# A change to a kernel

A Trainium2 kernel in raw Bass. Each change is traced through the code before it is run; then its result is given, and at the end why.

## The inputs

From the reference program:

~~~python
D_MODEL = 1024
BATCH = 1
SEQ = 1024
DEPTH = 2
GRID_W = 64
CTX_LEN = 256
MLA_HEADS = 8
MLA_NOPE = 64
MLA_ROPE = 32
MLA_V = 64
MLA_QK = MLA_NOPE + MLA_ROPE
MLA_WIDTH = MLA_HEADS * MLA_V
Q_RANK = 256
KV_RANK = 128
SC_WIDTH = 256
SC_K = 3
CF_WIDTH = 256
CF_K = 31
D_MIX = MLA_WIDTH + SC_WIDTH + CF_WIDTH
IN_SPLITS = (Q_RANK, KV_RANK, MLA_ROPE, MLA_WIDTH, SC_WIDTH, SC_WIDTH, SC_WIDTH, SC_WIDTH, 2 * CF_WIDTH, CF_WIDTH)
D_IN = Q_RANK + KV_RANK + MLA_ROPE + MLA_WIDTH + 4 * SC_WIDTH + 3 * CF_WIDTH
ROPE_THETA = 10000.0
Q_BLOCK = 128
EPS = 1e-6
LN_EPS = 1e-5
DEPTH_2 = 1
N_BRANCH = 3
BRANCH_WIDTH = 512
SSM_HEADS = 8
SSM_HEAD_DIM = 64
SSM_INNER = 512
SSM_GROUPS = 2
SSM_STATE = 128
SSM_CONV = 4
SSD_CHUNK = 128
SSM_XBC = SSM_INNER + 2 * SSM_GROUPS * SSM_STATE
SB_HEADS = 4
SB_HEAD_DIM = 128
SB_INNER = 512
SB_BLOCK = 128
GDN_HEADS = 4
GDN_HEAD_DIM = 128
GDN_INNER = 512
GDN_CONV = 4
GDN_CHUNK = 64
MOE_GROUPS = 4
EXPERTS_PER_GROUP = 8
N_EXPERTS = 32
def setup_inputs(seed=0):
    out = dict(first_inputs(seed))
    for name, value in second_inputs(seed + 1).items():
        if name != "x":
            out[name + "_2"] = value
    return out
def setup_inputs(seed=0):
    import zlib
    import numpy as np
    out = dict(_drawn_inputs(seed))
    spreads = {}
    factors = {'ctx': 4.997,
     'q_norm_w': 8.0,
     'kv_norm_w': 8.0,
     'q_head_norm_w': 8.0,
     'k_head_norm_w': 8.0,
     'cf_conv_b': 7.451,
     'cf_ln_w': 8.0,
     'cf_ln_b': 8.0,
     'cf_pw_b': 7.261,
     'b_ada_2': 3.131,
     'norm_mix_2': 8.0,
     'norm_ffn_2': 6.846,
     'ssm_conv_b_2': 33.77,
     'ssm_d_2': 64.0,
     'ssm_norm_2': 8.0,
     'sb_q_norm_2': 8.0,
     'sb_k_norm_2': 8.0,
     'gdn_a_log_2': 2.676,
     'gdn_norm_2': 8.0,
     'b_group_2': 25.211,
     'b_router_2': 8.0}
    for name, (base, spread) in spreads.items():
        noise = np.random.default_rng([zlib.crc32(name.encode()), seed]).standard_normal(out[name].shape)
        drawn = base * np.exp(spread * noise) if base else spread * noise
        out[name] = jnp.asarray(drawn.astype(out[name].dtype))
    for name, factor in factors.items():
        out[name] = (out[name] * factor).astype(out[name].dtype)
    return out
~~~

## The kernel

This version passes the check below. Parts that the changes do not touch are left out, as marked.

~~~python
from contextlib import ExitStack, contextmanager
import numpy as np
import concourse.bass as bass
from concourse import mybir
ALU = mybir.AluOpType
ACT = mybir.ActivationFunctionType
AX = mybir.AxisListType
F32 = mybir.dt.float32
F32R = mybir.dt.float32r
P = 128
D = 1024
DK = D // P
SEQ = 1024
# ... lines 14 to 18 left out
HEADS, NOPE, ROPE, VD = 8, 64, 32, 64
# ... lines 20 to 66 left out
def vector_rows(a):
# ... lines 68 to 72 left out
    def add_turned(name, tile, ap):
        row = tiles[tile]
        add(name, tile, ap, QK)
        half = ROPE // 2
# ... lines 77 to 107 left out
def opening(nc, k, a):
    rows, tiles = vector_rows(a)
    k.at = {name: (tile, row) for name, tile, row, _, _, _, _ in rows}
# ... lines 111 to 116 left out
    with ExitStack() as es, stage(nc, names) as s, nc.Block() as block:
        def sb(n, shape, dt=F32):
            return es.enter_context(sbuf(nc, n, shape, dt))
# ... lines 120 to 128 left out
        bank = [es.enter_context(psum(nc, f"open_ps{i}", [P, 512], F32)) for i in range(4)]
# ... lines 130 to 168 left out
        def _(pe):
# ... lines 170 to 172 left out
            def add_up(b):
                wd = blocks[b][1]
# ... lines 175 to 216 left out
        def _(act):
# ... lines 218 to 221 left out
            def square(b):
                t0, wd, _ = blocks[b]
# ... lines 224 to 256 left out
        def _(dve):
            def add_squares(b):
                wd = blocks[b][1]
# ... lines 260 to 300 left out
            def take_rest(b):
                t0, wd, which = blocks[b]
                for j in range(DK):
                    dve.wait_ge(s.rounded, b * DK + j + 1)
                    nc.vector.scalar_tensor_tensor(k.h_r[:, j, t0:t0 + wd], k.h[:, j, t0:t0 + wd], mod[:, j, which:which + 1],
                                                   k.x_r[:, j, t0:t0 + wd].bitcast(F32), ALU.add, ALU.subtract).then_inc(s.rest, 1)
# ... lines 307 to 354 left out
def split_matmul(nc, out, lhs, rhs, start, stop, **kw):
    nc.tensor.matmul(out, lhs[1], rhs[0], start=start, stop=False, **kw)
    nc.tensor.matmul(out, lhs[0], rhs[1], start=False, stop=False, **kw)
    return nc.tensor.matmul(out, lhs[0], rhs[0], start=False, stop=stop, **kw)
# ... lines 359 to 362 left out
def split_gemm(nc, k, name, parts, blocks, extra=None):
# ... lines 364 to 367 left out
    with ExitStack() as es, stage(nc, names) as s, nc.Block() as block:
        w, rest = es.enter_context(sbuf_views(nc, f"{name}_w", [P, 2, DK, P]))
# ... lines 370 to 444 left out
def finish_modulation(nc, k, acc, bias, n_chunks, conds, dst):
    tile, row = k.at[bias]
    with stage(nc, "summed biased") as s, nc.Block() as block, psum(nc, "ahead_ps", [P, 512], F32) as ps:
# ... lines 448 to 453 left out
        def _(dve):
            dve.wait_ge(s.summed, 1)
            for i in range(2):
                at = min(i, conds - 1) * n_chunks
# ... lines 458 to 469 left out
def rms_modulate(nc, k, blocks, factor, mod, shift_at, kept=None):
    src, dst = k.x, k.h
    names = "kept0 kept1 kept2 squared summed logged root_ready scaled shifted rounded rest"
    with ExitStack() as es, stage(nc, names) as s, nc.Block() as block:
# ... lines 474 to 524 left out
        def _(dve):
            def take_rest(i):
                t0, w, which = blocks[i]
                for j in range(DK):
                    dve.wait_ge(s.rounded, i * DK + j + 1)
                    nc.vector.scalar_tensor_tensor(k.h_r[:, j, t0:t0 + w], dst[:, j, t0:t0 + w],
                                                   mod[:, shift_at + j, which:which + 1],
                                                   k.x_r[:, j, t0:t0 + w].bitcast(F32), ALU.add, ALU.subtract)\
                        .then_inc(s.rest, 1)
# ... lines 534 to 579 left out
def conv_branches(nc, k, l, w_in, cf_pw, blocks, u, sc):
# ... lines 581 to 587 left out
    with ExitStack() as es:
# ... lines 589 to 619 left out
        def to_chunks(buf, first, func):
            def evac(p, c, b, ps, slot):
                t0, w, _ = blocks[b]
                at = 2 * p + (first + c)
# ... lines 624 to 634 left out
            def sb(n, shape):
                return es2.enter_context(sbuf(nc, n, shape, F32))
# ... lines 637 to 722 left out
def attention_weights(nc, k, a, l, es):
# ... lines 724 to 728 left out
    def loads(sp):
        w_uq = a.w_uq[l].rearrange("(k p) (h n) -> p k h n", p=P, h=HEADS)
        half = ROPE // 2
# ... lines 732 to 799 left out
def attention(nc, k, a, l, last, cq, ckv, kr, heads, ahead, to_clear):
# ... lines 801 to 825 left out
    def at_x(name, cols, at, dtype=F32):
# ... lines 827 to 836 left out
    whole, hi, rest = {"q": qt, "k": kt}, {"q": q_hi, "k": k_hi}, {"q": q_rest, "k": k_rest}
# ... lines 838 to 842 left out
    with ExitStack() as es, stage(nc, names) as s, nc.Block() as block:
        def sb(n, shape, dt=F32):
            return es.enter_context(sbuf(nc, n, shape, dt))
# ... lines 846 to 855 left out
        S = [es.enter_context(psum(nc, f"scores{i}", [P, 512], F32)) for i in range(2)]
# ... lines 857 to 1111 left out
        def _(dve):
# ... lines 1113 to 1139 left out
            def take_rest(g, i):
                kind, t0, w = made[i]
                t = slice(t0, t0 + w)
                dve.wait_ge(s.hi_made, upto(g, i))
                nc.vector.tensor_tensor(rest[kind][g % 2][0:QK, t], whole[kind][g % 2][0:QK, t],
                                        hi[kind][g % 2][0:QK, t].bitcast(F32), ALU.subtract).then_inc(s.rest_made, 1)
# ... lines 1146 to 1229 left out
def project_residual(nc, k, name, w, src, src_r, blocks, mod, gate_at, kept, squares=False):
# ... lines 1231 to 1236 left out
    with ExitStack() as es, stage(nc, FIRST + "w_in0 w_in1 x_in0 x_in1 split rounded rest products added squared summed") as s, nc.Block() as block:
        wt, rest = es.enter_context(sbuf_views(nc, f"{name}_w", [P, 2, DK, P]))
# ... lines 1239 to 1308 left out
        def _(dve):
# ... lines 1310 to 1318 left out
            for b, (t0, w_, _) in enumerate(blocks):
                here = slice(t0 - first, t0 - first + w_)
                for j in range(DK):
# ... lines 1322 to 1325 left out
                    nc.vector.tensor_tensor(src_r[:, j, here], src[:, j, here], k.h_r[:, j, here].bitcast(F32), ALU.subtract)\
                        .then_inc(s.rest, 1)
# ... lines 1328 to 1388 left out
SMALL = DECAYS + GDN_HEADS
IDENT, UPTO, BEFORE, NEG_AFTER, NEG_FROM, NEG_ONES, LEVEL0 = range(7)
LEVELS = 7
SUB = 32
# ... lines 1393 to 1397 left out
def conv_gemm(nc, k, name, w_in, first, convs, wt, bias, more, activated=False):
# ... lines 1399 to 1403 left out
    with ExitStack() as es:
        ring = es.enter_context(sbuf(nc, f"{name}_ring", [P, 2, 2, SEQ], F32))
        def evac(p, c, b, ps, slot):
            return nc.scalar.activation(ring[:, slot, c, b * 512:(b + 1) * 512], ps, ACT.Copy)
        def before(act, s, g):
            act.wait_ge(s.conv_steps, g * steps + steps)
        parts, at = [], 0
# ... lines 1411 to 1414 left out
        def convolve(block, s, walk, prime):
            @block.vector
            def _(dve):
                prime(dve, s.conv_steps, 2 * steps)
                def pair(g, slot, part, p, turn):
                    if len(part) < 5:
                        return
                    buf, chunk0, at = part[4]
# ... lines 1423 to 1453 left out
def small_projections(nc, k, a):
    w_in = a.w_in_2[0].rearrange("(k p) n -> p k n", p=P)
    names = "loaded rounded rest wide_made wide_kept products x_step act_step"
    with ExitStack() as es, stage(nc, names) as s, nc.Block() as block:
        def sb(n, shape):
            return es.enter_context(sbuf(nc, n, shape, F32))
        w = sb("small_w", [P, DK, SMALL])
        w_hi, w_rest = (es.enter_context(sbuf(nc, n, [P, DK, SMALL], F32R)) for n in ("small_hi", "small_rest"))
# ... lines 1462 to 1479 left out
        def _(pe):
            pe.wait_ge(s.rest, 1)
# ... lines 1482 to 1491 left out
        def _(dve):
# ... lines 1493 to 1495 left out
            nc.vector.tensor_tensor(w_rest[:, :, :], w[:, :, :], w_hi[:, :, :].bitcast(F32), ALU.subtract).then_inc(s.rest, 1)
# ... lines 1497 to 1506 left out
        def _(act):
            step = Chain(act, s.act_step)
            act.wait_ge(s.loaded, 6 * 16)
            nc.scalar.activation(w_hi[:, :, :], w[:, :, :], ACT.Copy).then_inc(s.rounded, 1)
            for b in range(2):
                act.wait_ge(s.wide_made, b + 1)
                nc.scalar.activation(wide[:, b * 512:(b + 1) * 512], wide_ps[b][0:SMALL, :], ACT.Copy).then_inc(s.wide_kept, 1)
# ... lines 1514 to 1519 left out
def delta_prepare(nc, k, v, d):
# ... lines 1521 to 1524 left out
    with ExitStack() as es, stage(nc, names) as s, nc.Block() as block:
        def sb(n, shape):
            return es.enter_context(sbuf(nc, n, shape, F32))
# ... lines 1528 to 1600 left out
        def _(act):
# ... lines 1602 to 1604 left out
            nc.scalar.activation(gcol[:, :, :], cols, ACT.Copy).then_inc(s.cols_step, 1)
            nc.scalar.activation(egc[:, :, :], cols, ACT.Exp).then_inc(s.cols_step, 1)
            for c in range(NT2):
# ... lines 1608 to 1615 left out
                nc.scalar.activation(k.y[:, H:2 * H, here(c)], kt[:, :, :], ACT.Copy).then_inc(s.k_kept, 1)
        @block.vector
        def _(dve):
# ... lines 1619 to 1626 left out
            def differences(c):
# ... lines 1628 to 1632 left out
                nc.vector.tensor_tensor(x, g_row[:, :, :], over_tokens(gcol[:, c, :], H, P), ALU.subtract).then_inc(s.g_read, 1)
# ... lines 1634 to 1669 left out
def invert_blocks(nc, d):
    def program(block, s, walk, prime):
# ... lines 1672 to 1686 left out
        def _(sp):
            sp.wait_ge(s.inverse_step, 3 + 2 * (SUB - 1) + 1)
            with nc.allow_non_contiguous_dma("the 32 by 32 blocks of the diagonal"):
                for image, src in ((d.image0, d.lower), (d.image1, d.upper)):
                    whole = image.rearrange("n (s t) -> n s t", t=P)
                    for b in range(P // SUB):
                        at = slice(b * SUB, (b + 1) * SUB)
                        n = GDN_HEADS * NT2
                        sp.dma_start(whole[:, at, at], src[b * n:(b + 1) * n, :, :]).then_inc(s.images_out, 16)
            sp.wait_ge(s.images_out, 2 * (P // SUB) * 16)
    return program
def delta_chunks(nc, k, v, d):
# ... lines 1699 to 1702 left out
    with ExitStack() as es, stage(nc, names) as s, nc.Block() as block:
# ... lines 1704 to 1728 left out
        def _(pe):
# ... lines 1730 to 1737 left out
            def corrections32(c):
# ... lines 1739 to 1743 left out
                m.then_inc(s.d_made, 1)
                for h in heads:
                    m = nc.tensor.matmul(d1_ps[:, h, :], ys[:, h, :], x1[c % 2][:, h, :], start=True, stop=True)
                m.then_inc(s.d_made, 1)
# ... lines 1748 to 1753 left out
            def corrections64(c):
# ... lines 1755 to 1758 left out
                m.then_inc(s.d_made, 1)
# ... lines 1760 to 1815 left out
        def _(act):
            def keep(n):
                act.wait_ge(s.y_made, n + 1)
                if n:
                    act.wait_ge(s.d_made, 3 * (n // 2) + 2 * (n % 2))
                nc.scalar.activation(ys[:, :, :], y_ps[:, :, :], ACT.Copy).then_inc(s.ys_kept, 1)
            def keep_w(c):
# ... lines 1823 to 1825 left out
                nc.scalar.activation(wt[:, :, :], w_ps[:, :, :], ACT.Copy, scale=-1.0).then_inc(s.wt_kept, 1)
# ... lines 1827 to 1829 left out
            for c in range(NT2):
# ... lines 1831 to 1836 left out
                nc.scalar.activation(vn[:, :, :], v_ps[c % 2][:, :, :], ACT.Copy).then_inc(s.vn_kept, 1)
# ... lines 1838 to 1840 left out
                nc.scalar.activation(v[:, :, here(c)], o_ps[:, :, :], ACT.Copy).then_inc(s.o_kept, 1)
# ... lines 1842 to 1844 left out
        def _(dve):
# ... lines 1846 to 1861 left out
            def correct32(c):
                dve.wait_ge(s.d_made, 3 * c + 1)
                x = x0[c % 2][:, :, :]
                nc.vector.tensor_tensor(x, x, d0_ps[:, :, :], ALU.subtract).then_inc(s.x0_step, 1)
                correct_t(c, 2, 0)
            def correct_t(c, n, done):
                dve.wait_ge(s.d_made, 3 * c + n)
# ... lines 1869 to 1871 left out
                nc.vector.tensor_tensor(x, x, d1_ps[:, :, :], ALU.subtract).then_inc(s.x1_step, 1)
# ... lines 1873 to 1915 left out
            def sb(n, shape):
                return es2.enter_context(sbuf(nc, n, shape, F32))
# ... lines 1918 to 1933 left out
def stick_breaking(nc, k, a):
# ... lines 1935 to 1940 left out
    PIECES = [(0, 0), (1, 0), (0, 1), (1, 1)]
# ... lines 1942 to 1959 left out
    with ExitStack() as es, stage(nc, names) as s, nc.Block() as block:
        def sb(n, shape, dt=F32):
            return es.enter_context(sbuf(nc, n, shape, dt))
# ... lines 1963 to 1971 left out
        bank = [es.enter_context(psum(nc, f"sbb{i}", [P, 512], F32)) for i in range(8)]
# ... lines 1973 to 1983 left out
        def w_rest(x):
            return k.x_r[:, :, x * P:(x + 1) * P]
        def w_hi(x):
# ... lines 1987 to 2007 left out
        def _(pool):
            for h in range(H):
                for x in range(2):
                    pool.wait_ge(w_in_sem[x], 16 * (h + 1))
                    nc.gpsimd.tensor_tensor(w_hi(x), w_raw(x), all_ones(k), ALU.mult).then_inc(s.split, 1)
                    pool.wait_ge(s.split, 4 * h + 2 * x + 1)
                    nc.gpsimd.tensor_tensor(w_rest(x), w_raw(x), w_hi(x).bitcast(F32), ALU.subtract).then_inc(s.split, 1)
# ... lines 2015 to 2104 left out
        def _(act):
            nc.scalar.preload_act_table_set(LN_EXP)
            for j in range(DK):
                act.wait_ge(v_in[j % 4], 16 * (j // 4 + 1))
                nc.scalar.activation(v_hi(j), v_raw(j), ACT.Copy).then_inc(s.v_rounded, 1)
            nc.scalar.activation(ident_r[:, :], k.ident, ACT.Copy).then_inc(s.rounded, 1)
            act.wait_ge(s.mask_in, 16)
            nc.scalar.activation(mask_r[:, :], mask[:, 1, :], ACT.Copy).then_inc(s.rounded, 1)
            nc.scalar.activation(from_r[:, :], k.mats[:, NEG_FROM, :], ACT.Copy).then_inc(s.rounded, 1)
            for t in range(NT2):
                act.wait_ge(s.v_made, t + 1)
                nc.scalar.activation(vt[:, t, :], bank[t][:, :], ACT.Copy).then_inc(s.v_kept, 1)
# ... lines 2117 to 2139 left out
            def keep(n):
                h, qb, _ = items[n]
                act.wait_ge(s.weighed, n + 1)
                nc.scalar.activation(k.y[:, 4 + h, qb * 512:(qb + 1) * 512], out_bank[qb][:, :], ACT.Copy).then_inc(s.o_kept, 1)
# ... lines 2144 to 2168 left out
        def _(dve):
            nc.vector.tensor_scalar(qs[:, :], col(k, "sb_q"), float(P) ** -0.5, None, ALU.mult).then_inc(s.scaled, 1)
            for j in range(DK):
                dve.wait_ge(s.v_rounded, j + 1)
                nc.vector.tensor_tensor(v_rest(j), v_raw(j), v_hi(j).bitcast(F32), ALU.subtract).then_inc(s.v_rest, 1)
# ... lines 2174 to 2218 left out
def state_space(nc, k, a):
# ... lines 2220 to 2222 left out
    with ExitStack() as es:
        def sb(n, shape, dt=F32):
            return es.enter_context(sbuf(nc, n, shape, dt))
# ... lines 2226 to 2230 left out
        def activate(first, last):
            def before(act, s, g):
# ... lines 2233 to 2252 left out
        with stage(nc, names) as s, nc.Block() as block, ExitStack() as es2:
# ... lines 2254 to 2261 left out
            def normed_part(i, c):
                half, g = norms[i]
                return k.y[:, 2 * g + c, half * 512:(half + 1) * 512]
            @block.sync
            def _(sp):
                d = a.ssm_d_2[0].rearrange("(c two) -> two c", two=2)
                for half in range(2):
                    with nc.allow_non_contiguous_dma("eight numbers"):
                        sp.dma_start(dcol[half * HD:(half + 1) * HD, :], d[half].partition_broadcast(HD)).then_inc(s.d_in, 16)
# ... lines 2271 to 2294 left out
            def _(pe):
# ... lines 2296 to 2335 left out
                for c in range(NC):
# ... lines 2337 to 2355 left out
                    for h in range(H):
                        j, half = divmod(h, 2)
# ... lines 2358 to 2365 left out
            def _(act):
                nc.scalar.preload_act_table_set(LN_EXP)
                nc.scalar.activation(ident_r[:, :], k.ident, ACT.Copy).then_inc(s.rounded, 1)
                nc.scalar.activation(after_r[:, :], k.mats[:, NEG_AFTER, :], ACT.Copy).then_inc(s.rounded, 1)
                act.wait_ge(s.col_made, 1)
                nc.scalar.activation(nacol[:, :, :], s_ps[:, :, 0:NC], ACT.Copy, scale=-1.0).then_inc(s.col_kept, 1)
                act.wait_ge(s.col_kept, 1)
                def weights(c):
                    act.wait_ge(s.rows_made, c + 1)
                    if c >= 2:
                        act.wait_ge(s.y_made, c - 1)
                    nc.scalar.activation(dec[:, c, :].unsqueeze(2), rows[:, :, P - 1:P], ACT.Exp)
                    for i in range(2):
                        nc.scalar.activation(ea[c % 2][:, 4 * i:4 * i + 4, :], rows[:, 4 * i:4 * i + 4, :], ACT.Exp)\
                            .then_inc(s.ea_made, 1)
                    if c < NC - 1:
                        act.wait_ge(s.pair_made, c + 1)
                        if c >= 2:
                            act.wait_ge(s.s_made, c - 1)
                        nc.scalar.activation(bt[c % 2][:, :, :], bc_ps[c % 2][:, 0:G, :], ACT.Copy).then_inc(s.bt_kept, 1)
                    act.wait_ge(s.masked, c + 1)
                    for h in range(H):
                        m = nc.scalar.activation(seg[c % 2][:, h, :], rows[:, h, :], ACT.Exp, bias=nacol[:, c, h:h + 1])
                    m.then_inc(s.seg_made, 1)
                def square(i):
                    half, g = norms[i]
# ... lines 2392 to 2420 left out
            def _(dve):
# ... lines 2422 to 2462 left out
                def norm(i):
                    half, g = norms[i]
# ... lines 2465 to 2485 left out
def merge(nc, k, a, dst):
    w_in = a.w_in_2[0].rearrange("(k p) n -> p k n", p=P)
    w_br = a.w_branch_2[0].rearrange("i (k p) n -> p i k n", p=P)
    BK, NB = 4, 3
    names = FIRST + "gw_in0 gw_in1 split y_rounded y_rest products sigmoided multiplied summed"
    with ExitStack() as es, stage(nc, names) as s, nc.Block() as block:
        w, rest = es.enter_context(sbuf_views(nc, "merge_w", [P, 2, DK + BK, P]))
# ... lines 2493 to 2514 left out
        def _(sp):
            sp.sem_inc(s.products, 8)
            for i in range(NB):
                def turn(m):
# ... lines 2519 to 2529 left out
        def _(pool):
            for i in range(NB):
                def turn(m):
                    for u in range(2):
# ... lines 2534 to 2541 left out
                        nc.gpsimd.tensor_tensor(rest[:, u, here, :], w[:, u, here, :], hi[:, u, here, :].bitcast(F32),
                                                ALU.subtract).then_inc(s.split, 1)
                turns(pool, i, turn)
        @block.tensor
        def _(pe):
            for i in range(NB):
                def turn(m):
# ... lines 2549 to 2571 left out
        def _(act):
            for i in range(NB):
                if i:
                    act.wait_ge(s.products, 8 + 32 * i)
                for n in range(2 * BK):
                    if i == 0 and n >= BK:
                        round_first(nc, act, s, hi[:, 0, 0:DK, :], w[:, 0, 0:DK, :], n - BK)
                    nc.scalar.activation(y_hi(n), y_half(k.y, i, n), ACT.Copy).then_inc(s.y_rounded, 1)
                def turn(m):
# ... lines 2581 to 2588 left out
        def _(dve):
            dve.sem_inc(s.multiplied, 4)
            dve.sem_inc(s.summed, 1)
            for i in range(NB):
# ... lines 2593 to 2598 left out
                def turn(m):
# ... lines 2600 to 2614 left out
N_GROUPS, PER_GROUP = 4, 8
N_EXPERTS = N_GROUPS * PER_GROUP
ROUTES = N_GROUPS + N_EXPERTS
FF = 512
FK = FF // P
# ... lines 2620 to 2625 left out
def route(nc, k, a, r, mod, shift_at, scale_at):
# ... lines 2627 to 2630 left out
    with ExitStack() as es, stage(nc, names) as s, nc.Block() as block:
        def sb(n, shape, dt=F32):
            return es.enter_context(sbuf(nc, n, shape, dt))
# ... lines 2634 to 2654 left out
        both = sb("both", [P, T + 1, N_EXPERTS])
# ... lines 2656 to 2668 left out
        S = [es.enter_context(psum(nc, f"sums_ps{i}", [P, 512], F32)) for i in range(2)]
# ... lines 2670 to 2747 left out
        def _(act):
            nc.scalar.preload_act_table_set(LN_EXP)
            for b in range(2):
                act.wait_ge(s.summed, b + 1)
                nc.scalar.activation(lns[b][:, :], S[b][:, :], ACT.Ln, bias=k.eps, scale=1.0 / D).then_inc(s.logged, 1)
# ... lines 2753 to 2755 left out
            nc.scalar.activation(token_root[:, :], token_ps, ACT.Ln, bias=k.eps, scale=1.0 / D).then_inc(s.token_logged, 1)
            act.wait_ge(s.token_logged, 1)
            nc.scalar.activation(token_root[:, :], token_root[:, :], ACT.Exp, scale=-0.5).then_inc(s.token_root, 1)
            for b, (t0, n, _) in enumerate(X_BLOCKS):
# ... lines 2760 to 2764 left out
                nc.scalar.activation(raw[:, b, :], L[b][:, :], ACT.Copy).then_inc(s.logits_kept, 1)
# ... lines 2766 to 2778 left out
        def _(dve):
# ... lines 2780 to 2831 left out
            V.tensor_tensor(ge[:, :, :], lg[:, :, 0:G], spread(gm, G), ALU.subtract).then_inc(s.onehot_ready, 1)
            V.tensor_tensor(dm[:, :], m2[:, :], m1[:, :], ALU.subtract).then_inc(s.onehot_ready, 1)
            dve.wait_ge(s.ranks_made, 1)
            experts_iota = iotas[:, IOTA_BLOCK:IOTA_BLOCK + N_EXPERTS]
            step(V.tensor_tensor(more[:, :, :], cnt_ps.unsqueeze(2).broadcast_to([P, N_EXPERTS, 7]),
                                 row(IOTA_FULL + 1, 7, True, N_EXPERTS), ALU.is_gt))
            step(V.tensor_reduce(nb[:, :], more[:, :, :], AX.X, ALU.add))
            step(V.tensor_tensor_scan(bend[:, :], one[:, :], nb[:, :], 0.0, ALU.mult, ALU.add))
            step(V.tensor_tensor(nb[:, :], bend[:, :], nb[:, :], ALU.subtract))
            step(V.tensor_tensor(nb[:, :], nb[:, :], experts_iota, ALU.subtract))
            step(V.tensor_scalar(nb[:, :], nb[:, :], float(N_EXPERTS - 1), float(P), ALU.add, ALU.mult))
            step(V.scalar_tensor_tensor(pos[:, :, :], rank_ps[:, 0:T, :], float(P) - 0.5,
                                        nb[:, :].unsqueeze(1).broadcast_to([P, T, N_EXPERTS]), ALU.is_ge, ALU.mult))
            step(V.scalar_tensor_tensor(pos[:, :, :], experts_iota.unsqueeze(1).broadcast_to([P, T, N_EXPERTS]), float(P),
# ... lines 2846 to 2862 left out
            step(V.tensor_tensor(cmp[:, :, :], bend[:, :].unsqueeze(1).broadcast_to([P, SPARE, N_EXPERTS]),
                                 iotas[:, IOTA_BLOCK:IOTA_BLOCK + SPARE].unsqueeze(2).broadcast_to([P, SPARE, N_EXPERTS]),
                                 ALU.is_le))
            step(V.tensor_reduce(bef[:, 0:SPARE], cmp[:, :, :], AX.X, ALU.add))
            step(V.tensor_scalar(bef[:, 0:SPARE], bef[:, 0:SPARE], float(N_EXPERTS - 1), None, ALU.min))
            ev = cmp[:, 0, 0:SPARE // 2]
            step(V.tensor_tensor(ev, iotas[:, IOTA_BLOCK:IOTA_BLOCK + SPARE:2],
                                 bend[:, N_EXPERTS - 1:N_EXPERTS].broadcast_to([P, SPARE // 2]), ALU.is_lt))
            step(V.tensor_reduce(bef[:, SPARE:SPARE + 1], ev, AX.X, ALU.add))
            step(V.tensor_scalar(bef[:, SPARE:SPARE + 1], bef[:, SPARE:SPARE + 1], 1.0, None, ALU.max))
            step(V.tensor_copy(r.block_expert[:, :], bef[0:1, :]))
            dve.wait_ge(s.act_step, 2)
            step(V.tensor_reduce(gs[:, :], ge[:, :, :], AX.X, ALU.add))
            step(V.tensor_scalar(den[:, :], dm[:, :], 1.0, None, ALU.add))
            step(V.tensor_tensor(den[:, :], den[:, :], gs[:, :], ALU.mult))
            step(V.reciprocal(r.weight[:, 0, :], den[:, :]))
            step(V.tensor_tensor(r.weight[:, 1, :], r.weight[:, 0, :], dm[:, :], ALU.mult))
            dve.wait_ge(s.table_made, 1)
            step(V.tensor_copy(table[:, :], table_ps[:, 0:NB]))
            step(V.tensor_tensor(table[:, :], table[:, :], table_ps[:, 1:NB + 1], ALU.subtract))
            step(V.tensor_copy(r.idx[:, 0:NB], table[:, :]))
def prefetch_experts(nc, k, a, r):
    for u in range(2):
        for dst, src, sem in ((r.wg[u], a.w_gate_2, r.gate_in[u]), (r.wu[u], a.w_up_2, r.up_in[u])):
# ... lines 2887 to 2898 stand in the diff
        def sb(n, shape, dt=F32):
# ... lines 2900 to 2917 stand in the diff
            gp, up = (es.enter_context(psum(nc, n, [P, FF], F32)) for n in ("gp", "up"))
# ... lines 2919 to 2934 stand in the diff
                for b in range(2, FIXED):
                    load_up((None, b), b % 2, b)
                    if b >= 3:
                        sp.wait_ge(s.d_made, 2 * (b - 2))
                        load(wd[(b - 1) % 2], w_down, b - 1, down_in[(b - 1) % 2])
                sp.wait_ge(s.d_made, 2 * (FIXED - 2))
                load(wd[1], w_down, FIXED - 1, down_in[1])
                with sp.Fori(0, turns) as i:
                    e = [sp.value_load(r.block_expert[0:1, bass.ds(2 * i + u, 1)], min_val=0, max_val=N_EXPERTS - 1)
                         for u in range(2)]
                    for u in range(2):
                        load_up((i, FIXED + u), u, e[u])
                    for u in range(2):
                        sp.wait_ge(s.d_made, count((i, FIXED + u), 2, -2))
                        load(wd[u], w_down, e[u], down_in[u])
            @block.gpsimd
            def _(pool):
                def gather(u, at):
                    pool.indirect_dma_start(xb[u][:, :], None, r.rows,
                                            bass.IndirectOffsetOnAxis(ap=at.bitcast(U32), axis=0)).then_inc(gathered[u], 16)
                for b in range(FIXED + 1):
# ... lines 2956 to 2958 left out
                with pool.Fori(0, turns) as i:
                    for c in range(2):
                        b = (i, FIXED + 1 + c)
                        u = 1 - c
                        pool.wait_ge(s.xt_made, count(b, 2, -2))
                        nc.gpsimd.tensor_copy(ix[u][:, :], idx[:, bass.ds(2 * i + (FIXED + 1 + c), 1)])\
# ... lines 2965 to 2968 left out
                    for u in range(2):
                        pool.wait_ge(stored[u], count((i, FIXED), 8, 16))
                        pool.wait_ge(gathered[u], count((i, FIXED), 8, 32 - 16 * u))
            @block.tensor
            def _(pe):
                def turn_x(b, u):
                    pe.wait_ge(gathered[u], count(b, 8, 16 - 8 * u))
                    for half in range(2):
                        if later(b):
                            pe.wait_ge(s.x_rest, count(b, 2, half - 1))
                        for q in range(4):
                            c = 4 * half + q
                            m = nc.tensor.transpose(xp[half][:, q, :], each_nth(xb[u], DK, c), k.ident)
                        m.then_inc(s.xt_made, 1)
                def gate_up(b, u):
                    pe.wait_ge(s.x_rest, count(b, 2, 2))
                    for p in range(PIECES):
                        if p == 0 and later(b):
# ... lines 2987 to 3015 stand in the diff
                    gate_up((None, b), b % 2)
                    if b:
                        turn_a((None, b - 1), 1 - b % 2)
                    turn_x((None, b + 1), 1 - b % 2)
                    if b:
                        down((None, b - 1), 1 - b % 2)
                turn_a((None, FIXED - 1), 1)
                down((None, FIXED - 1), 1)
                with pe.Fori(0, turns) as i:
                    for u in range(2):
                        gate_up((i, FIXED + u), u)
                        if u:
                            turn_a((i, FIXED), 0)
                        turn_x((i, FIXED + u + 1), 1 - u)
                    down((i, FIXED), 0)
                    turn_a((i, FIXED + 1), 1)
                    down((i, FIXED + 1), 1)
            @block.scalar
            def _(act):
                def round_weights(b, u, p):
                    if p == 0:
# ... lines 3037 to 3052 stand in the diff
                def keep_a(b):
# ... lines 3054 to 3060 stand in the diff
                    act.wait_ge(s.d_kept, count(b, 2, 2))
                    act.dma_start(r.out_rows[bass.ds(rows, P), :], yb[u][:, :]).then_inc(stored[u], 16)
                round_x((None, 0))
                for p in range(4):
                    round_weights((None, 0), 0, p)
                def step(this, before, after, next_weights, last, u):
                    round_weights(this, u, 4)
                    if last:
                        store(last, u)
# ... lines 3070 to 3087 stand in the diff
                    for p in range(4):
                        round_weights((i, FIXED), 0, p)
# ... lines 3090 to 3103 stand in the diff
                        chunks = slice(4 * half, 4 * half + 4)
                        nc.vector.tensor_tensor(x_rest[:, chunks, :], xp[half][:, :, :], x_hi[:, chunks, :].bitcast(F32),
# ... lines 3106 to 3112 stand in the diff
                def keep_rows(b, u):
                    if later(b, 1):
                        dve.wait_ge(stored[u], count(b, 8, -8 * u))
                    for half in range(2):
                        dve.wait_ge(s.d_made, count(b, 2, half + 1))
                        nc.vector.tensor_copy(yb[u][:, half * 512:(half + 1) * 512], dp[half][:, :]).then_inc(s.d_kept, 1)
                rest_x((None, 0))
                for p in range(4):
                    take_rest((None, 0), 0, p)
# ... lines 3122 to 3144 stand in the diff
    with ExitStack() as es, stage(nc, names) as s, nc.Block() as block:
        def sb(n, shape):
            return es.enter_context(sbuf(nc, n, shape, F32))
        ig = sb("gate_diag", [P, DK, P])
        gate = sb("gate_rows", [P, D])
        y = [[sb(f"slot_rows{u}{i}", [P, D]) for i in range(2)] for u in range(2)]
        o = [sb(f"out_rows{u}", [P, D]) for u in range(2)]
        gps = [es.enter_context(psum(nc, f"gate_ps{i}", [P, 512], F32)) for i in range(2)]
        xps = [es.enter_context(psum(nc, f"x_ps{i}", [P, DK, P], F32)) for i in range(2)]
        gathered, stored = (s.gathered0, s.gathered1), (s.out0, s.out1)
        @block.gpsimd
        def _(pool):
            for t in range(NT2):
                if t >= 2:
                    pool.wait_ge(s.out_ready, t - 1)
                for i in range(2):
# ... lines 3161 to 3176 left out
        def _(act):
            for h in range(2):
                act.wait_ge(s.spread_made, h + 1)
                nc.scalar.activation(gate[:, h * 512:(h + 1) * 512], gps[h][:, :], ACT.Copy).then_inc(s.spread_kept, 1)
# ... lines 3181 to 3211 left out
        def sb(n, shape, dt=F32):
            return es.enter_context(sbuf(nc, n, shape, dt))
# ... lines 3214 to 3243 left out
def shape_constants():
# ... lines 3245 to 3270 left out
    half = ROPE // 2
# ... lines 3272 to 3286 left out
        def sb(n, shape):
            return es.enter_context(sbuf(nc, n, shape, F32))
# ... lines 3289 to 3300 left out
        k.h, k.h_r = es.enter_context(sbuf_views(nc, "h_t", [P, DK, T1]))
# ... lines 3302 to 3318 left out
~~~

## The check

Each version is built for the chip and then run in the instruction-level simulator with its race detector on. The run must end, and the outputs must be finite and agree with the reference within bounds. A version can fail by a data race, a semaphore race, a deadlock, NaN or inf, wrong values, a read of memory that it has not written, or a refusal by the build. The simulator fills memory that was never written with NaN and refuses most reads of bytes that still belong to an earlier tile. The race detector takes semaphore waits and drains, with what follows from them, as order. Queue order serves between TensorE's matmuls and transposes, except in the row-tile case below; on another engine it does not order a compute instruction's write after an earlier compute instruction's read, whatever the distance. It also counts as data races, when nothing orders them, two engines on one PSUM bank and 32-partition quadrant, reads included; two matmuls from different row tiles of one tiling mode into one bank and quadrant; and two Pool instructions in which different Q7 cores both read or both write the same 16 partitions, the cores being counted from each operand's start partition. A wait on an engine's compute instruction covers its earlier compute instructions. Most reads of SBUF or PSUM bytes last written under another tensor's name are refused, padding included.

## Change 1, to the kernel above

~~~diff
--- before.py
+++ after.py
@@ -2887,12 +2887,23 @@
             nc.sync.dma_start(dst[:, :, :], src[0, u].rearrange("(p k) n -> p k n", p=P)).then_inc(sem, 16)
 def experts(nc, k, a, r):
     w_gate, w_up, w_down = a.w_gate_2[0], a.w_up_2[0], a.w_down_2[0]
-    FIXED, PIECES, RING = N_EXPERTS, 8, 4
+    FIXED, PIECES, RING, SPLIT = N_EXPERTS, 8, 4, 2
+    STEP = PIECES + SPLIT
     def count(b, per, extra):
         turn, base = b
         return base * per + extra if turn is None else turn * (2 * per) + (base * per + extra)
     def each_nth(x, n, i):
         return x[:, :].rearrange("p (m n) -> p n m", n=n)[:, i, :]
+    def piece(b, p):
+        turn, base = b
+        if turn is not None:
+            return turn * (2 * STEP) + (FIXED * STEP + PIECES * (base - FIXED) + p if p < PIECES else
+                                        FIXED * STEP + 2 * PIECES + SPLIT * (base - FIXED) + p - PIECES)
+        if p < PIECES:
+            return max(STEP * base - SPLIT, 0) + p
+        return STEP * base + STEP + p - (SPLIT if base < FIXED - 1 else STEP)
+    def ring(b, p):
+        return piece((0, b[1]) if b[0] is not None else b, p) % RING
     def later(b, than=0):
         return b[0] is not None or b[1] > than
     with ExitStack() as es:
@@ -2900,18 +2911,21 @@
             return es.enter_context(sbuf(nc, n, shape, dt))
         turns = nc.values_load(r.block_expert[0:1, SPARE:SPARE + 1], min_val=1, max_val=SPARE // 2)
         names = ("down_in0 down_in1 idx_copied gathered0 gathered1 xt_made x_hi x_rest w_hi w_rest "
-                 "used silu_done mult_done a_made a_kept d_made d_kept stored0 stored1")
+                 "used silu_done mult_done a_made a_kept a_rest d_made d_kept stored0 stored1")
         with stage(nc, names) as s, nc.Block() as block:
             def two(n, shape, dt=F32):
                 return [sb(f"{n}{u}", shape, dt) for u in range(2)]
             flat_h = k.h[:, :, :].rearrange("p a b -> p (a b)")
             wd = [flat_h[:, u * FK * D:(u + 1) * FK * D].rearrange("p (k n) -> p k n", n=D) for u in range(2)]
+            flat_h_r = k.h_r[:, :, :].rearrange("p a b -> p (a b)")
+            wd_r = [flat_h_r[:, u * FK * D:(u + 1) * FK * D].rearrange("p (k n) -> p k n", n=D) for u in range(2)]
             idx = r.idx
             ix = two("ix", [P, 1], I32)
             w_hi = sb("expert_hi", [P, RING, 2, FF], F32R)
             xb = two("xb", [P, D])
             x_hi, x_rest = sb("x_hi", [P, DK, P], F32R), sb("x_rest", [P, DK, P], F32R)
             sg, at = sb("sg", [P, FF]), sb("abt", [P, FK, P])
+            at_hi, at_rest = sb("abt_hi", [P, SPLIT, P], F32R), sb("abt_rest", [P, SPLIT, P], F32R)
             ab, yb = two("ab", [P, FF]), two("yb", [P, D])
             xp = [es.enter_context(psum(nc, f"xp{i}", [P, 4, P], F32)) for i in range(2)]
             ap = es.enter_context(psum(nc, "ap", [P, 4, P], F32))
@@ -2919,16 +2933,23 @@
             dp = [es.enter_context(psum(nc, f"dp{i}", [P, 512], F32)) for i in range(2)]
             down_in, gathered, stored = (s.down_in0, s.down_in1), (s.gathered0, s.gathered1), (s.stored0, s.stored1)
             def weights(u, p, rest):
+                if p >= PIECES:
+                    return (wd_r if rest else wd)[u][:, p - PIECES, :].rearrange("p (a n) -> p a n", a=2)
                 plain, view = (r.wg[u], r.wg_r[u]) if p < 4 else (r.wu[u], r.wu_r[u])
                 return (view if rest else plain)[:, 2 * (p % 4):2 * (p % 4) + 2, :]
             @block.sync
             def _(sp):
                 def load(dst, src, e, sem):
                     sp.dma_start(dst, src[bass.ds(e, 1)].rearrange("o (p k) n -> p (o k) n", p=P)).then_inc(sem, 16)
+                def two_before(b):
+                    turn, base = b
+                    if turn is None:
+                        return None, base - 2
+                    return turn - 1, base
                 def load_up(b, u, e):
-                    sp.wait_ge(s.used, count(b, 8, 4 - 2 * PIECES))
+                    sp.wait_ge(s.used, piece(two_before(b), 3) + 1)
                     load(r.wg[u][:, :, :], w_gate, e, r.gate_in[u])
-                    sp.wait_ge(s.used, count(b, 8, 8 - 2 * PIECES))
+                    sp.wait_ge(s.used, piece(two_before(b), 7) + 1)
                     load(r.wu[u][:, :, :], w_up, e, r.up_in[u])
                 for u in range(2):
                     load(wd[u], w_down, u, down_in[u])
@@ -2987,29 +3008,38 @@
                             pe.wait_ge(s.silu_done, count(b, 1, 0))
                         if p == 4 and later(b):
                             pe.wait_ge(s.mult_done, count(b, 1, 0))
-                        pe.wait_ge(s.w_rest, count(b, PIECES, p + 1))
+                        pe.wait_ge(s.w_rest, piece(b, p) + 1)
                         for jj in range(2):
                             j = 2 * (p % 4) + jj
                             m = split_matmul(nc, (gp if p < 4 else up)[:, :], (x_hi[:, j, :], x_rest[:, j, :]),
-                                             (w_hi[:, p % RING, jj, :], weights(u, p, True)[:, jj, :]),
+                                             (w_hi[:, ring(b, p), jj, :], weights(u, p, True)[:, jj, :]),
                                              start=j == 0, stop=j == DK - 1)
                         m.then_inc(s.used, 1)
                 def turn_a(b, u):
                     pe.wait_ge(s.mult_done, count(b, 1, 1))
                     if later(b):
-                        pe.wait_ge(s.a_kept, count(b, 1, 0))
+                        pe.wait_ge(s.a_kept, count(b, 2, 0))
+                        pe.wait_ge(s.a_rest, count(b, 1, 0))
                     for q in range(FK):
                         m = nc.tensor.transpose(ap[:, q, :], each_nth(ab[u], FK, q), k.ident)
                     m.then_inc(s.a_made, 1)
                 def down(b, u):
-                    pe.wait_ge(s.a_kept, count(b, 1, 1))
+                    pe.wait_ge(s.a_kept, count(b, 2, 2))
+                    pe.wait_ge(s.a_rest, count(b, 1, 1))
                     pe.wait_ge(down_in[u], count(b, 8, 16 - 8 * u))
+                    if later(b):
+                        pe.wait_ge(s.d_kept, count(b, 2, 0))
+                    for j in range(SPLIT):
+                        pe.wait_ge(s.w_rest, piece(b, PIECES + j) + 1)
+                        for half in range(2):
+                            m = split_matmul(nc, dp[half][:, :], (at_hi[:, j, :], at_rest[:, j, :]),
+                                             (w_hi[:, ring(b, PIECES + j), half, :], weights(u, PIECES + j, True)[:, half, :]),
+                                             start=j == 0, stop=False)
+                        m.then_inc(s.used, 1)
                     for half in range(2):
-                        if later(b):
-                            pe.wait_ge(s.d_kept, count(b, 2, half - 1))
-                        for j in range(FK):
+                        for j in range(SPLIT, FK):
                             m = nc.tensor.matmul(dp[half][:, :], at[:, j, :], wd[u][:, j, half * 512:(half + 1) * 512],
-                                                 start=j == 0, stop=j == FK - 1)
+                                                 start=False, stop=j == FK - 1)
                         m.then_inc(s.d_made, 1)
                 turn_x((None, 0), 0)
                 for b in range(FIXED):
@@ -3037,16 +3067,21 @@
                         act.wait_ge(r.gate_in[u], count(b, 8, 16 - 8 * u))
                     if p == 4:
                         act.wait_ge(r.up_in[u], count(b, 8, 16 - 8 * u))
+                    if p == PIECES:
+                        act.wait_ge(down_in[u], count(b, 8, 16 - 8 * u))
                     if p >= RING or later(b):
-                        act.wait_ge(s.used, count(b, PIECES, p - RING + 1))
-                    nc.scalar.activation(w_hi[:, p % RING, :, :], weights(u, p, False), ACT.Copy).then_inc(s.w_hi, 1)
+                        act.wait_ge(s.used, piece(b, p) - RING + 1)
+                    nc.scalar.activation(w_hi[:, ring(b, p), :, :], weights(u, p, False), ACT.Copy).then_inc(s.w_hi, 1)
+                def round_down(b, u):
+                    for j in range(SPLIT):
+                        round_weights(b, u, PIECES + j)
                 def round_x(b):
                     for half in range(2):
                         act.wait_ge(s.xt_made, count(b, 2, half + 1))
                         nc.scalar.activation(x_hi[:, 4 * half:4 * half + 4, :], xp[half][:, :, :], ACT.Copy)\
                             .then_inc(s.x_hi, 1)
                 def gate(b):
-                    act.wait_ge(s.used, count(b, PIECES, 4))
+                    act.wait_ge(s.used, piece(b, 3) + 1)
                     if later(b):
                         act.wait_ge(s.mult_done, count(b, 1, 0))
                     nc.scalar.activation(sg[:, :], gp[:, :], ACT.Silu).then_inc(s.silu_done, 1)
@@ -3054,7 +3089,8 @@
                     act.wait_ge(s.a_made, count(b, 1, 1))
                     if later(b):
                         act.wait_ge(s.d_made, count(b, 2, 0))
-                    nc.scalar.activation(at[:, :, :], ap[:, :, :], ACT.Copy).then_inc(s.a_kept, 1)
+                    nc.scalar.activation(at_hi[:, :, :], ap[:, 0:SPLIT, :], ACT.Copy).then_inc(s.a_kept, 1)
+                    nc.scalar.activation(at[:, SPLIT:FK, :], ap[:, SPLIT:FK, :], ACT.Copy).then_inc(s.a_kept, 1)
                 def store(b, u):
                     turn, base = b
                     rows = base * P if turn is None else turn * (2 * P) + base * P
@@ -3070,18 +3106,22 @@
                     for p in range(5, 8):
                         round_weights(this, u, p)
                     gate(this)
+                    if before:
+                        round_down(before, 1 - u)
                     if next_weights:
-                        for p in range(3):
+                        for p in range(2):
                             round_weights(after, 1 - u, p)
                     if before:
                         keep_a(before)
                     round_x(after)
                     if next_weights:
-                        round_weights(after, 1 - u, 3)
+                        for p in range(2, 4):
+                            round_weights(after, 1 - u, p)
                 for b in range(FIXED):
                     step((None, b), (None, b - 1) if b else None, (None, b + 1), b < FIXED - 1,
                          (None, b - 2) if b >= 2 else None, b % 2)
                 store((None, FIXED - 2), 0)
+                round_down((None, FIXED - 1), 1)
                 keep_a((None, FIXED - 1))
                 store((None, FIXED - 1), 1)
                 with act.Fori(0, turns) as i:
@@ -3090,14 +3130,22 @@
                     for u in range(2):
                         step((i, FIXED + u), (i, FIXED) if u else None, (i, FIXED + u + 1), u == 0, None, u)
                     store((i, FIXED), 0)
+                    round_down((i, FIXED + 1), 1)
                     keep_a((i, FIXED + 1))
                     store((i, FIXED + 1), 1)
             @block.vector
             def _(dve):
                 def take_rest(b, u, p):
-                    dve.wait_ge(s.w_hi, count(b, PIECES, p + 1))
-                    nc.vector.tensor_tensor(weights(u, p, True), weights(u, p, False), w_hi[:, p % RING, :, :].bitcast(F32),
+                    dve.wait_ge(s.w_hi, piece(b, p) + 1)
+                    nc.vector.tensor_tensor(weights(u, p, True), weights(u, p, False), w_hi[:, ring(b, p), :, :].bitcast(F32),
                                             ALU.subtract).then_inc(s.w_rest, 1)
+                def rest_down(b, u):
+                    for j in range(SPLIT):
+                        take_rest(b, u, PIECES + j)
+                def rest_a(b):
+                    dve.wait_ge(s.a_kept, count(b, 2, 1))
+                    nc.vector.tensor_tensor(at_rest[:, :, :], ap[:, 0:SPLIT, :], at_hi[:, :, :].bitcast(F32), ALU.subtract)\
+                        .then_inc(s.a_rest, 1)
                 def rest_x(b):
                     for half in range(2):
                         dve.wait_ge(s.x_hi, count(b, 2, half + 1))
@@ -3106,7 +3154,7 @@
                                                 ALU.subtract).then_inc(s.x_rest, 1)
                 def multiply(b, u):
                     dve.wait_ge(s.silu_done, count(b, 1, 1))
-                    dve.wait_ge(s.used, count(b, PIECES, 8))
+                    dve.wait_ge(s.used, piece(b, 7) + 1)
                     if later(b, 1):
                         dve.wait_ge(s.a_made, count(b, 1, -1))
                     nc.vector.tensor_tensor(ab[u][:, :], up[:, :], sg[:, :], ALU.mult).then_inc(s.mult_done, 1)
@@ -3122,23 +3170,32 @@
                 def step(this, before, after, next_weights, u):
                     for p in range(4, 8):
                         take_rest(this, u, p)
+                    if before:
+                        rest_down(before, 1 - u)
                     if next_weights:
-                        for p in range(3):
+                        for p in range(2):
                             take_rest(after, 1 - u, p)
                     multiply(this, u)
+                    if before:
+                        rest_a(before)
                     rest_x(after)
                     if next_weights:
-                        take_rest(after, 1 - u, 3)
+                        for p in range(2, 4):
+                            take_rest(after, 1 - u, p)
                     if before:
                         keep_rows(before, 1 - u)
                 for b in range(FIXED):
                     step((None, b), (None, b - 1) if b else None, (None, b + 1), b < FIXED - 1, b % 2)
+                rest_down((None, FIXED - 1), 1)
+                rest_a((None, FIXED - 1))
                 keep_rows((None, FIXED - 1), 1)
                 with dve.Fori(0, turns) as i:
                     for p in range(4):
                         take_rest((i, FIXED), 0, p)
                     for u in range(2):
                         step((i, FIXED + u), (i, FIXED) if u else None, (i, FIXED + u + 1), u == 0, u)
+                    rest_down((i, FIXED + 1), 1)
+                    rest_a((i, FIXED + 1))
                     keep_rows((i, FIXED + 1), 1)
 def combine(nc, k, r, mod, gate_at, out):
     names = "spread_ready spread_made spread_kept gathered0 gathered1 turned dve_step out_ready out0 out1"
~~~

### Trace

1. The hunks in order.
 - `SPLIT = 2`, `STEP = 10`, `piece`, `ring`: a new running index over weight pieces, replacing `count(b, PIECES, ...)`.
 - New semaphore `a_rest`, view `wd_r` on `k.h_r`, tiles `at_hi` and `at_rest` ([P, 2, 128] F32R, 1 KiB each per partition).
 - `weights` serves `p >= 8` from `wd`/`wd_r`; `load_up` waits through `two_before`.
 - PE: `gate_up`, `turn_a` and `down` get new counts; `down` splits chunks 0 and 1 into three matmuls each.
 - ACT: `round_down`; `keep_a` becomes two activations, each with an increment of `a_kept`.
 - DVE: `rest_down` and `rest_a`; the steps are reordered.

2. Does `piece` match the order in which the three engines go? ACT rounds b=0 p0-7 (0..7), b=1 p0-7 (8..15), down 0 (16, 17), then b=2 p0 (18).
 - The formula gives `10*1-2 = 8`, `0+10+8-2 = 16` and `10*2-2 = 18`.
 - For b=31: 308..315, down 30 at 316 and 317, down 31 at `310+10+8-10 = 318` and 319. The total is 320 = `FIXED * STEP`.
 - In a turn: F at 320..327, F+1 at 328..335, down F at 336 and 337, down F+1 at 338 and 339.
 - PE runs `gate_up(b)`, `turn_a`, `turn_x`, `down(b-1)`, which increments `used` in the same order. DVE does p4-7, `rest_down`, p0-1, p2-3, also the same order. The numbering agrees everywhere.

3. Are the ring slots safe? A turn adds 20 and 320 % 4 = 0, so `ring` with turn 0 gives the right slot in every turn. ACT writes piece n after `used >= n - 3`, so PE has finished n-4. PE had waited on `w_rest` for n-4, so the DVE read of that slot is covered as well.

4. Does the ring deadlock? Take step b, a middle trip.
 - ACT: down piece 10b+6 needs `used >= 10b+3`. Next p0 (10b+8) needs 10b+5, and p1 needs 10b+6, all of which `gate_up(b)` alone supplies.
 - Next p2 (10b+10) needs 10b+7, the first down piece of b-1. That needs `a_rest` and `w_rest` from DVE.
 - DVE does `rest_down`, p0, p1, `multiply(b)` and `rest_a(b-1)` before it waits for p2, and ACT does `keep_a` before p2. No cycle results.
 - For the tail, 318 needs 315, and 319 needs 316; `down(30)` comes before `turn_a(31)` on PE. It advances.
 - In a turn, F p3 (323) needs 320, which is all the fixed pieces. Pieces 338 and 339 need 335 and 336, supplied by `gate_up(F+1)` and the first `used` of `down(F)`.

5. Do the loads overwrite weights too early? Fixed b waits for `piece((None, b-2), 3) + 1`, the exact last reader of `wg`. At turn 0, u=0 the value is 324 - 20 = 304, while b=30 needs 302; u=1 gives 312 = 308+4 exactly. For `wu` the values are 308 (306 needed) and 316 (316 needed). All are reached by fixed work. The expression subtracts one from the loop variable; nothing printed shows that refused.

6. `wd` is now rounded and overwritten in place through `wd_r`. The load of block b-1 waits `d_made >= 2*(b-2)`, which is after `down(b-3)`, the last use of that buffer. ACT's read and DVE's write of chunks 0 and 1 precede PE's read through `w_hi` and `w_rest`, and DVE's chain covers ACT. Chunks 2 and 3 stay plain and are read under the name the load wrote. ACT and PE both wait on `down_in[u]`, whose value for b=32 is 272 = 17 loads of 16. That closes.

7. Accumulation in `dp`: `start=j == 0` opens each of two distinct banks, and all later matmuls pass `start=False`. The Trainium skill's PSUM page has `first_mm` clear only its own bank, so the interleaved halves keep separate sums. PE waits `d_kept >= 2*base` before writing either bank, so both reads of the previous block have ended. `keep_rows` half 0 waits for the `d_made` that ends `dp[0]`, while PE goes on only in `dp[1]`.

8. `at_hi`, `at_rest`, `at` reuse: `keep_a(b)` waits `d_made >= 2b`, hence after `down(b-1)`, which itself waited on `a_rest`. DVE writes `at_rest` after `a_kept >= 2b+1`, whose ACT instruction follows that same wait. No hazard is found here.

9. Now the `ap` bank. Its shape is `[P, 4, P]` F32: 4 x 128 x 4 = 2048 bytes, exactly one PSUM bank over 128 partitions. ACT issues:
 `nc.scalar.activation(at_hi[:, :, :], ap[:, 0:SPLIT, :], ACT.Copy).then_inc(s.a_kept, 1)`
 `nc.scalar.activation(at[:, SPLIT:FK, :], ap[:, SPLIT:FK, :], ACT.Copy).then_inc(s.a_kept, 1)`
 DVE issues `dve.wait_ge(s.a_kept, count(b, 2, 1))` and then reads `ap[:, 0:SPLIT, :]`. Can the second activation still be reading the bank?
 - For b=0, DVE passes at `a_kept = 1`. Only the first activation is then complete; the second brings 2.
 - For b=5, DVE passes at 11 and the second activation brings 12. For b=31 it is 63 against 64. In a turn the value is `4*turn + 65` for F, against 66.
 - A wait on a compute instruction covers that engine's earlier compute instructions, not the later one. ACT's second activation has no wait on `a_rest`, so the opposite order is missing too.
 - DVE has no wait between `multiply` and the subtraction except this one.

10. Could disjoint columns excuse it? Columns 0..255 and 256..511 of the bank differ in address, but the Trainium skill's PSUM page says that two engines in one bank and 32-partition quadrant collide even at disjoint columns, ScalarE read with VectorE read included. All four quadrants are shared. The check also counts reads as races there.

11. Is this only a rare interleaving? In step 1, DVE may be parked at `a_kept >= 1`; the first activation's increment releases it just as ACT goes on to its second. The two reads lack order in any schedule, for every block. By contrast `rest_x` reads `xp[half]` while ACT may read `xp[1 - half]`, which is a different 2 KiB bank, so that older pattern has no such conflict.

12. Remaining places: `turn_a` waits both `a_kept >= 2*base` and `a_rest >= base` before rewriting `ap`, so PE's write is ordered after all reads. New operands are legal: ACT and DVE read PSUM and write SBUF, the subtraction has one PSUM input, and the matmul operands are SBUF. The two new tiles add 2 KiB per partition; the full total cannot be formed.

13. Weighing: counts, slots, loads and progress all close. One fault stays open, DVE's `rest_a` against ACT's second `keep_a` activation on the `ap` bank, first met for block 0 in step 1. The forecast is that the race detector reports a PSUM bank conflict there.

Verdict before the run: it fails with a data race (chance of passing: 5 in 100).

### Result

The version failed with a data race.

~~~text
PsumBankConflict: PSUM bank conflict (core 0): DVE READ(ap_26596) and the earlier Activation READ(ap_26596) both use PSUM bank 2, partitions 0-31, and nothing orders them: the earlier instruction is Activation instruction #2032 and engine DVE is only synchronized with Activation instructions through #2031.
Prior Instruction I-30549 : ACT Activation out=[dt.float32@abt_26587_set+256:[[512, 128], [1, 256]]] in=[dt.float32@ap_26596_set+256:[[512, 128], [1, 256]], 0, 1, 0] func=ActivationFunctionType.Copy  update:S[a_kept]++1
Current Instruction I-31860 : DVE TensorTensor wait:S[a_kept]>=1 out=[dt.float32r@abt_rest_26589_set:[[256, 128], [1, 256]]] in=[dt.float32@ap_26596_set:[[512, 128], [1, 256]], dt.float32@abt_hi_26588_set:[[256, 128], [1, 256]]] op=AluOpType.subtract  update:S[a_rest]++1
~~~

## Trying a fix

Step 9 found it: Activation #2032 (I-30549) is `keep_a`'s second copy, `ap+256`; I-31860 is `rest_a`, ordered only through #2031 by `a_kept>=1`. The repair must order both ACT reads before DVE's: `count(b, 2, 2)`. No other printed wait on `a_kept` stops after one copy.

~~~diff
--- before.py
+++ after.py
@@ -3144,5 +3144,5 @@
                         take_rest(b, u, PIECES + j)
                 def rest_a(b):
-                    dve.wait_ge(s.a_kept, count(b, 2, 1))
+                    dve.wait_ge(s.a_kept, count(b, 2, 2))
                     nc.vector.tensor_tensor(at_rest[:, :, :], ap[:, 0:SPLIT, :], at_hi[:, :, :].bitcast(F32), ALU.subtract)\
                         .then_inc(s.a_rest, 1)
~~~

For block 0 the wait becomes 2, and for block 31 it becomes 64, so both ACT reads of `ap` precede DVE's. The second copy waits on nothing from `rest_a`, and `turn_a` still waits on `a_rest`, so no cycle forms. No space or increment is added. The remaining risk is a hidden fault in the in-place `wd_r` views, the loop counts or the accuracy; the traced chains there close, so passing is likely. Chance of passing: 87 in 100.

The patched version passed the check.

The pass confirms that `count(b, 2, 2)` cures the fault: both ACT reads of `ap` end before `rest_a` reads it, and no second fault showed; the patched version was not run on a chip. It gives up only the overlap of the second copy with DVE's subtraction, which the bank rule forbids anyway. The split of the copy and the rest of the change stay. No other printed place needs the same mend. The try's "must" is too strong: leaving `rest_a` as it was and making ACT's second copy wait for this block's `a_rest` would also have ordered the two reads.

## Why change 1 failed

The deciding rule stands in the check and in the Trainium skill's PSUM page: two engines on one bank and quadrant conflict where nothing orders them, reads and disjoint columns included. Before the change `keep_a` was one activation and DVE did not read `ap`, so no such pair existed. A chip would be harmed if the reads overlap: that page measured ScalarE-read with VectorE-read raising `PSUM_COLLISION`, with mostly wrong data. This kernel on a chip is not run.

The trace in hindsight. Step 9 decided it, with 10 supplying the bank rule.

Step 9's "DVE has no wait between `multiply` and the subtraction except this one" holds only where `rest_a(before)` directly follows `multiply(this)` in `step`. For block 31 and for F+1 in a turn, the waits of `rest_x`, `keep_rows` and `rest_down` also stand between; none of them covers the second copy of that block's `keep_a`, so the finding stands.

Step 4 is false in "supplied by `gate_up(F+1)` and the first `used` of `down(F)`": `gate_up(F+1)` ends with piece 335 and so brings `used` to 336, which alone supplies both 335 and 336, while the first `used` of `down(F)` brings 337. The slip does not change the finding that the ring advances.

The patched version's pass settles, for the simulator and the inputs run, the doubts on `ring`, the loads, progress and the subtraction in `turn - 1`, and shows that the space total fits.

To carry over. When one engine's access to a PSUM bank is split into two instructions with an increment each, check that another engine on the same bank and 32-partition quadrant is ordered against both, even where it only reads and its own columns are ready after the first. It may wait for the last increment, or the second instruction may wait for it.
